# Two-layer transformer trunk with forgetting attention, latent attention and squared-ReLU FFNs

A Trainium2 kernel in Tile, and a series of changes to it. Each change is traced through the code, then its result is given.

The kernel keeps activations transposed, as eight [128, 512] tiles, and streams packed weights through `emit_piece`, which splits each piece into a high and a low part so that `three` can form an fp32-grade product from three float32r matmuls. Layer one runs forgetting attention over eight head pairs and a feed-forward block in four chunks; layer two runs latent attention over four pairs and a second feed-forward block, closed by a final norm. In `attention` each step's softmax is turned `SKEW = 3` steps later, while a `Filler` inserts projection work between the steps. TensorE writes eight PSUM banks shared by the tags `acc`, `sc` and `tp`; ScalarE and VectorE evacuate and split them, and GpSimd runs most Newton steps of the reciprocal square root. Tracked dependencies and the slot counts of each tag order all engines; no semaphore is written by hand.

## The inputs

The reference program's inputs, by name, type and shape:

~~~text
x: float32 [1, 512, 1024]
norm_mix_g: float32 [2, 1024]
norm_ffn_g: float32 [2, 1024]
fox_w_in: float32 [1, 1024, 3088]
fox_b_f: float32 [1, 16]
fox_w_out: float32 [1, 1024, 1024]
kv_norm_g: float32 [1024]
mla_w_kv_a: float32 [1024, 320]
mla_kv_a_norm_g: float32 [256]
mla_w_kv_b: float32 [256, 2048]
mla_w_q_a: float32 [1, 1024, 384]
mla_q_a_norm_g: float32 [1, 384]
mla_w_q_b: float32 [1, 384, 1536]
mla_w_out: float32 [1, 1024, 1024]
ffn_w_up: float32 [2, 1024, 4096]
ffn_w_down: float32 [2, 4096, 1024]
final_norm_g: float32 [1024]
~~~

## The kernel

This version passes the check below.

~~~python
import math
from contextlib import ExitStack
import numpy as np
import concourse.bass as bass
import concourse.tile as tile
from concourse import mybir
from concourse._compat import with_exitstack
from concourse.masks import make_identity
F32 = mybir.dt.float32
F32R = mybir.dt.float32r
I32 = mybir.dt.int32
AF = mybir.ActivationFunctionType
ALU = mybir.AluOpType
P = 128
D = 1024
S = 512
NB = S // P
KD = D // P
FH = 16
FHD = 64
MH = 8
NOPE = 128
ROPE = 64
KVR = 256
QR = 384
DFF = 4096
EPS = 1e-6
CLOSING = (1, 3, 4, 5, 6)
QK_SCALES = (FHD**-0.5, 1.0)
SKEW = 3
FILL1 = (12, 18)
FILL2 = (6, 6)
RP1 = 40
RP2 = 14
RSQRT_BITS = 0x5F3759DF
MASK = -3.0e38
NCH = DFF // D
V4_BEFORE = (5, 6)
def gain_columns():
    names = [("mix0", 8), ("ffn0", 8), ("kv", 8), ("mix1", 8), ("ffn1", 8), ("fin", 8), ("kva", 2), ("qa", 3), ("bf", 1)]
    at, out = 0, {}
    for n, w in names:
        out[n] = (at, w)
        at += w
    return out, at
GCOL, NG = gain_columns()
def pieces():
    out = [("f", 128)]
    out += [("qk", 1024)] * 2 + [("v", 1024)] * 4
    for p in range(1, FH // 2):
        out += [("v4", 1024)] * (2 * V4_BEFORE.count(p)) + [("qk", 1024)] * 2
    out += [("fo", 1024)] * 8
    out += [("ffn0", 1024)] * 64
    out += [("kva", 1024)] * 3
    out += [("qa", 1024)] * 3
    out += [("kvb_v", 1024), ("kvb_n", 1024)] + [("qb_r", 384), ("qb_n", 768)] * 2
    out += [("kvb_n", 1024), ("qb_r", 384), ("qb_n", 768), ("kvb_v", 1024), ("qb_r", 384), ("qb_n", 768)]
    out += [("mo", 1024)] * 8
    out += [("ffn1", 1024)] * 64
    return out
PIECES = pieces()
APART = [i for n in ("fo", "mo") for i in [j for j, p in enumerate(PIECES) if p[0] == n][3:5]]
OFFS = np.concatenate([[0], np.cumsum([P * w for _, w in PIECES])]).tolist()
ORDER = list(range(len(PIECES))) + list(range(len(PIECES) - KD, len(PIECES)))
@with_exitstack
def trunk(ctx: ExitStack, tc: tile.TileContext, xT, wts, gains, rope, out):
    nc = tc.nc
    const = ctx.enter_context(tc.tile_pool(name="const", bufs=1))
    wpool = ctx.enter_context(tc.tile_pool(name="wpool", bufs=3))
    rp = ctx.enter_context(tc.tile_pool(name="rp", bufs=RP1))
    tp_ = ctx.enter_context(tc.tile_pool(name="tmp", bufs=8))
    small = ctx.enter_context(tc.tile_pool(name="small", bufs=4))
    keep = ctx.enter_context(tc.tile_pool(name="keep", bufs=1, space=bass.MemoryType.DRAM))
    ps = ctx.enter_context(tc.tile_pool(name="ps", bufs=1, space=bass.MemoryType.PSUM))
    PSB = {"acc": 3, "sc": 2, "tp": 3}
    uid = [0]
    def nm(s):
        uid[0] += 1
        return f"{s}{uid[0]}"
    def bank(tag, shape=(P, S)):
        return ps.tile(list(shape), F32, tag=tag, name=nm(tag), bufs=PSB[tag])
    def rt(shape=(P, S)):
        return rp.tile(list(shape), F32R, tag="r", name=nm("r"))
    def tt(shape=(P, S)):
        return tp_.tile(list(shape), F32, tag="t", name=nm("t"))
    def f32(ap):
        return ap.bitcast(F32)
    mm = nc.tensor.matmul
    gsb = const.tile([P, NG], F32, name="gsb")
    nc.scalar.dma_start(gsb, gains)
    ident = const.tile([P, P], F32, name="ident")
    make_identity(nc, ident)
    ones = const.tile([P, 1], F32, name="ones")
    nc.vector.memset(ones, 1.0)
    warm = const.tile([P, 1], F32, name="warm")
    nc.scalar.copy(warm, ones)
    maskz = const.tile([P, S], F32, name="maskz")
    nc.gpsimd.memset(maskz, 0.0)
    nc.gpsimd.affine_select(
        out=maskz[:, S - P :], in_=maskz[:, S - P :], pattern=[[-1, P]], compare_op=ALU.is_ge, fill=MASK, base=0, channel_multiplier=1
    )
    def g(name, k=0):
        c = GCOL[name][0] + k
        return gsb[:, c : c + 1]
    def split(src, hi=None, lo=None):
        hi = rt() if hi is None else hi
        lo = rt() if lo is None else lo
        nc.scalar.copy(hi, src)
        nc.vector.tensor_tensor(lo, src, f32(hi), op=ALU.subtract)
        return hi, lo
    state = {"next": 0, "ready": {}}
    def emit_piece(n):
        i = ORDER[n]
        name, w = PIECES[i]
        raw = wpool.tile([P, 1024], F32, tag="raw", name=nm("raw"), bufs=2)
        nc.sync.dma_start(raw[:, :w], wts[OFFS[i] : OFFS[i] + P * w].rearrange("(p w) -> p w", p=P))
        if n in APART:
            his, los = [rt(), rt()], [rt(), rt()]
            for j in range(2):
                split(raw[:, j * S : (j + 1) * S], his[j], los[j])
            state["ready"][n] = [(his[k // 4][:, c], los[k // 4][:, c]) for k in range(KD) for c in [slice(k % 4 * P, k % 4 * P + P)]]
            return
        hi = wpool.tile([P, 1024], F32R, tag="whi", name=nm("whi"))
        lo = wpool.tile([P, 1024], F32R, tag="wlo", name=nm("wlo"))
        if name == "f":
            hv, lv = (t.rearrange("p (k c) -> p k c", c=P) for t in (hi, lo))
            rv = raw[:, :w].rearrange("p (k c) -> p k c", c=FH)
            nc.vector.memset(f32(hi), 0.0)
            nc.vector.memset(f32(lo), 0.0)
            nc.scalar.copy(hv[:, :, :FH], rv)
            nc.vector.tensor_tensor(lv[:, :, :FH], rv, f32(hv[:, :, :FH]), op=ALU.subtract)
        else:
            nc.scalar.copy(hi[:, :w], raw[:, :w])
            nc.vector.tensor_tensor(lo[:, :w], raw[:, :w], f32(hi[:, :w]), op=ALU.subtract)
        state["ready"][n] = (hi, lo)
    AHEAD = 1
    def piece(expect):
        n = state["next"]
        assert PIECES[ORDER[n]][0] == expect, (PIECES[ORDER[n]], expect)
        state["next"] += 1
        for j in range(n, min(n + 1 + AHEAD, len(ORDER))):
            if j not in state["ready"]:
                emit_piece(j)
        return state["ready"].pop(n)
    def three(dst, whi, wlo, xhi, xlo, start, stop, flip=False):
        if flip:
            mm(dst, xhi, whi, start=start, stop=False)
            mm(dst, xhi, wlo, start=False, stop=False)
            mm(dst, xlo, whi, start=False, stop=stop)
        else:
            mm(dst, whi, xhi, start=start, stop=False)
            mm(dst, whi, xlo, start=False, stop=False)
            mm(dst, wlo, xhi, start=False, stop=stop)
    def blocks(w, nk=KD, at=0):
        if isinstance(w, list):
            return w
        return [tuple(t[:, at + k * P : at + (k + 1) * P] for t in w) for k in range(nk)]
    def linear(dst, w, xs, nk=KD, at=0):
        for k, b in enumerate(blocks(w, nk, at)):
            three(dst, *b, *xs[k], k == 0, k == nk - 1)
    def scaled(x, gname, k):
        hi, lo = rt(), rt()
        nc.scalar.activation(out=hi, in_=x, func=AF.Copy, scale=g(gname, k))
        nc.vector.scalar_tensor_tensor(out=lo, in0=x, scalar=g(gname, k), in1=f32(hi), op0=ALU.mult, op1=ALU.subtract)
        return hi, lo
    def square_sum(acc, x, first, sq=None):
        if first:
            nc.scalar.activation(out=acc, in_=x, func=AF.Square)
        else:
            sq = tt(x.shape) if sq is None else sq
            nc.scalar.activation(out=sq, in_=x, func=AF.Square)
            nc.vector.tensor_tensor(acc, acc, sq, op=ALU.add)
    def rstd_of(acc, dim, mult=1.0, alone=False):
        nb = acc.shape[-1] // P
        ss = bank("tp", (P, nb))
        for tb in range(nb):
            mm(ss[:, tb : tb + 1], acc[:, tb * P : (tb + 1) * P], ones, start=True, stop=True)
        v, y, a = (small.tile([P, nb], F32, tag=f"rs{j}", name=nm("rs")) for j in range(3))
        nc.vector.tensor_scalar(v, ss, 1.0 / dim, EPS, op0=ALU.mult, op1=ALU.add)
        nc.vector.tensor_single_scalar(a.bitcast(I32), v.bitcast(I32), 1, op=ALU.arith_shift_right)
        nc.vector.tensor_scalar(y.bitcast(I32), a.bitcast(I32), -1, RSQRT_BITS, op0=ALU.mult, op1=ALU.add)
        for step in range(3):
            m = mult if step == 2 else 1.0
            if alone:
                nc.vector.tensor_tensor(a, y, y, op=ALU.mult)
                nc.vector.scalar_tensor_tensor(out=a, in0=a, scalar=-0.5 * m, in1=v, op0=ALU.mult, op1=ALU.mult)
                nc.vector.scalar_tensor_tensor(out=y, in0=a, scalar=1.5 * m, in1=y, op0=ALU.add, op1=ALU.mult)
            else:
                nc.gpsimd.tensor_tensor(a, y, y, op=ALU.mult)
                nc.gpsimd.tensor_tensor(a, a, v, op=ALU.mult)
                nc.gpsimd.tensor_scalar(a, a, -0.5 * m, 1.5 * m, op0=ALU.mult, op1=ALU.add)
                nc.gpsimd.tensor_tensor(y, a, y, op=ALU.mult)
        return y
    def along_tokens(r):
        nb = r.shape[-1]
        rb = bank("tp", (P, nb * P))
        for tb in range(nb):
            mm(rb[:, tb * P : (tb + 1) * P], r[:, tb : tb + 1].to_broadcast([P, P]), ident, start=True, stop=True)
        return rb
    def rstd_tile(r):
        rb = along_tokens(r)
        t = small.tile([P, S], F32, tag="rstd", name=nm("rstd"), bufs=2)
        nc.scalar.copy(t, rb)
        return t
    class Filler:
        def __init__(self):
            self.gens = []
            self.done = set()
        def add(self, key, gen):
            self.gens.append((key, gen))
        def run(self, n):
            while n > 0 and self.gens:
                key, gen = self.gens[0]
                c = next(gen, None)
                if c is None:
                    self.gens.pop(0)
                    self.done.add(key)
                else:
                    n -= c
        def until(self, key):
            while key not in self.done:
                self.run(1)
    def linear_gen(dst, w, xs, part=2):
        for k, b in enumerate(blocks(w)):
            three(dst, *b, *xs[k], k == 0, k == KD - 1)
            if (k + 1) % part == 0 and k + 1 < KD:
                yield 3 * part
    def soft_step(scs, n, biases):
        m, rs, r = (small.tile([P, 2], F32, tag=f"sm{j}", name=nm("sm"), bufs=4) for j in range(3))
        Ls = [tt(), tt()]
        for e in range(2):
            nc.vector.tensor_tensor_reduce(
                out=Ls[e][:, :n], in0=scs[e][:, :n], in1=biases[e], scale=-1.0, scalar=3.4e38, op0=ALU.add, op1=ALU.min, accum_out=m[:, e : e + 1]
            )
        for e in range(2):
            nc.scalar.activation(
                out=Ls[e][:, :n], in_=Ls[e][:, :n], func=AF.Exp, scale=-1.0, bias=m[:, e : e + 1], accum_out=rs[:, e : e + 1]
            )
        nc.vector.reciprocal(r, rs)
        for e in range(2):
            nc.vector.tensor_scalar_mul(Ls[e][:, :n], Ls[e][:, :n], r[:, e : e + 1])
        return Ls
    def turn_unit(L, i, pth, ptl):
        n = (i + 1) * P
        tp = bank("tp")
        for j in range(i + 1):
            nc.tensor.transpose(tp[:, j * P : (j + 1) * P], L[:, j * P : (j + 1) * P], ident)
        src = tp[:, :n].rearrange("p (j q) -> p j q", q=P)
        nc.scalar.copy(pth[:, i : 4 * i + 1 : 3, :], src)
        nc.vector.tensor_tensor(ptl[:, i : 4 * i + 1 : 3, :], src, f32(pth[:, i : 4 * i + 1 : 3, :]), op=ALU.subtract)
    def attention(pairs, apool, start, scores, values, fill, per_step, out_gen):
        bufs = {}
        def turn(st, e):
            p, i, Ls = st
            if (p, e) not in bufs:
                bufs[p, e] = [apool.tile([P, 13, P], F32R, tag=t, name=nm(t), bufs=3) for t in ("pth", "ptl")]
            turn_unit(Ls[e], i, *bufs[p, e])
        steps = [(p, i) for p in range(pairs) for i in range(NB - 1, -1, -1)]
        ready = {}
        for n in range(len(steps) + SKEW + 1):
            if n < len(steps):
                p, i = steps[n]
                if i == NB - 1:
                    start(p)
                ready[n] = (p, i, soft_step(*scores(p, i)))
            elif n == len(steps):
                fill.add("out2", out_gen(["sc"] * 2))
            m = n - SKEW
            st = ready.pop(m, None)
            done = (m - 1) // NB if m > 0 and m % NB == 0 else None
            if done is not None:
                values(done, 0, *bufs.pop((done, 0)))
            if st:
                turn(st, 0)
            if done is not None:
                fill.run(per_step[1] if n < len(steps) else 6)
                values(done, 1, *bufs.pop((done, 1)))
            if st:
                turn(st, 1)
            if n < len(steps):
                fill.run(per_step[0])
    def out_begin(name, tags, outs, ready, part):
        mine = [(bank(t), blocks(piece(name))) for t in tags]
        outs += mine
        for ks in ((0, 2), (2, 4), (4, 6), (6, 7)):
            for pp, w in mine:
                for k in range(*ks):
                    while ready() <= k:
                        yield 1000
                    three(pp, *w[k], *part(k), k == 0, False)
                yield 3 * (ks[1] - ks[0])
    ctxs = []
    with ExitStack() as fx:
        vpool = fx.enter_context(tc.tile_pool(name="fox_v", bufs=12))
        apool = fx.enter_context(tc.tile_pool(name="fox_a", bufs=2))
        dpool = fx.enter_context(tc.tile_pool(name="fox_d", bufs=1, space=bass.MemoryType.DRAM))
        xs = [tt() for _ in range(KD)]
        for k in range(KD):
            nc.sync.dma_start(xs[k], xT[:, k, :])
            if k == 0:
                emit_piece(0)
            if k == 3:
                emit_piece(1)
        h = [scaled(xs[k], "mix0", k) for k in range(KD)]
        fps = bank("acc")
        linear(fps, piece("f"), h)
        acc = xs[0]
        for k in range(KD):
            square_sum(acc, xs[k], k == 0, xs[k])
        qk = {}
        qk_ps = []
        for _ in range(2):
            qk_ps.append(bank("acc"))
            linear(qk_ps[-1], piece("qk"), h)
            if len(qk_ps) == 1:
                r = rstd_of(acc, D)
        rstd = rstd_tile(r)
        def qk_parts(pp, scale):
            t = tt()
            nc.vector.scalar_tensor_tensor(out=t, in0=pp, scalar=scale, in1=rstd, op0=ALU.mult, op1=ALU.mult)
            return split(t)
        def proj(p):
            res = []
            for scale in QK_SCALES:
                pp = bank("acc")
                yield from linear_gen(pp, piece("qk"), h)
                res.append(qk_parts(pp, scale))
                qk[p] = res
                yield 6
        v2 = {}
        def value_parts(q, tb, src):
            vt = vpool.tile([P, 4, 2, FHD], F32R, tag="v", name=nm("v"))
            src = src.rearrange("p (h d) -> p h d", d=FHD)
            nc.scalar.activation(out=vt[:, :, 0, :], in_=src, func=AF.Copy, scale=r[:, tb : tb + 1])
            nc.vector.scalar_tensor_tensor(
                out=vt[:, :, 1, :], in0=src, scalar=r[:, tb : tb + 1], in1=f32(vt[:, :, 0, :]), op0=ALU.mult, op1=ALU.subtract
            )
            v2[q, tb] = vt
        def forget_sums():
            z, e = tt(), tt()
            z, e = z[:FH], e[:FH]
            nc.vector.tensor_tensor(z, fps[:FH], rstd[:FH], op=ALU.mult)
            nc.vector.tensor_scalar_add(z, z, gsb[:FH, GCOL["bf"][0] : GCOL["bf"][0] + 1])
            nc.scalar.activation(out=e, in_=z, func=AF.Abs)
            nc.scalar.activation(out=e, in_=e, func=AF.Exp, scale=-1.0)
            nc.vector.tensor_scalar_add(e, e, 1.0)
            nc.scalar.activation(out=e, in_=e, func=AF.Ln)
            cur = tt()[:FH]
            nc.vector.scalar_tensor_tensor(out=cur, in0=z, scalar=0.0, in1=e, op0=ALU.min, op1=ALU.subtract)
            nc.vector.tensor_scalar_mul(cur, cur, -1.0)
            d = 1
            while d < S:
                nxt = tt()[:FH]
                nc.vector.tensor_copy(nxt[:, :d], cur[:, :d])
                nc.vector.tensor_tensor(nxt[:, d:], cur[:, d:], cur[:, : S - d], op=ALU.add)
                cur, d = nxt, 2 * d
            csc = dpool.tile([FH, S], F32, name="csc")
            nc.sync.dma_start(csc, cur)
            return csc
        accs = [bank(t) for t in ("sc", "sc", "tp", "tp")]
        for kp in range(4):
            whi, wlo = piece("v")
            for tb in range(NB):
                for k2 in range(2):
                    k = kp * 2 + k2
                    c = slice(k2 * S, (k2 + 1) * S)
                    t = slice(tb * P, (tb + 1) * P)
                    three(accs[tb], whi[:, c], wlo[:, c], h[k][0][:, t], h[k][1][:, t], k == 0, k == KD - 1, flip=True)
            if kp == 0:
                qk[0] = [qk_parts(pp, scale) for pp, scale in zip(qk_ps, QK_SCALES)]
                csc = forget_sums()
        for tb in range(NB):
            for q in range(2):
                value_parts(q, tb, accs[tb][:, q * 256 : (q + 1) * 256])
        def v4_gen(q):
            ws = [piece("v4"), piece("v4")]
            for tb in range(NB):
                pp = bank("acc")[:, :256]
                t = slice(tb * P, (tb + 1) * P)
                for k in range(KD):
                    whi, wlo = ws[k // 4]
                    c = slice(k % 4 * 256, k % 4 * 256 + 256)
                    three(pp, whi[:, c], wlo[:, c], h[k][0][:, t], h[k][1][:, t], k == 0, k == KD - 1, flip=True)
                    if k == 3:
                        yield 6
                value_parts(q, tb, pp)
                yield 6
        nbs = {}
        def start(p):
            if p:
                fill.until(("qk", p))
            for q in (p, p + 1):
                if q < FH // 2 and q not in nbs:
                    nb = apool.tile([P, 2, S], F32, tag="nb", name=nm("nb"))
                    nc.sync.dma_start(nb, csc[2 * q : 2 * q + 2, :].partition_broadcast(P))
                    nbs[q] = nb
        def scores(p, i):
            n = (i + 1) * P
            q = slice(i * P, n)
            (qh, ql), (kh, kl) = qk[p]
            scs = [bank("sc"), bank("sc")]
            for a, b2, st, sp in ((qh, kh, True, False), (qh, kl, False, False), (ql, kh, False, True)):
                for e in range(2):
                    rows = slice(e * FHD, (e + 1) * FHD)
                    mm(scs[e][:, :n], a[rows, q], b2[rows, :n], start=st, stop=sp)
            nb = nbs[p]
            mask = maskz[:, S - P :].unsqueeze(1).to_broadcast([P, 2, P])
            nc.vector.tensor_tensor(nb[:, :, q], nb[:, :, q], mask, op=ALU.add)
            return scs, n, [nb[:, e, :n] for e in range(2)]
        def values(p, e, pth, ptl):
            if p >= 4:
                fill.until(("v4", 2 + (p - 4) // 2))
            if e == 0:
                ctxs.append(rt())
            cs = f32(ctxs[p])
            hd = 2 * p + e
            cx = bank("tp")
            for j in range(NB):
                w = v2[hd // 4, j][:, hd % 4].rearrange("p a d -> p (a d)")
                mm(cx[:, j * P :], w, pth[:, 4 * j : 3 * j + 4, :], start=j == 0, stop=False)
                mm(cx[:, j * P :], w, ptl[:, 4 * j : 3 * j + 4, :], start=False, stop=j == NB - 1)
            own = slice(e * FHD, (e + 1) * FHD)
            oth = slice((1 - e) * FHD, (2 - e) * FHD)
            nc.scalar.copy(cs[own], cx[oth])
            nc.vector.tensor_tensor(cs[own], cs[own], cx[own], op=ALU.add)
            whole[0] += e
        whole = [0]
        parts = {}
        def split_ctx(p):
            parts[p] = split(f32(ctxs[p]))
        outs = []
        fill = Filler()
        for p in range(1, FH // 2):
            for q in range(2):
                if V4_BEFORE[q] == p:
                    fill.add(("v4", q + 2), v4_gen(q + 2))
            fill.add(("qk", p), proj(p))
        def ctx_part(k):
            if k not in parts:
                split_ctx(k)
            return parts[k]
        def out_gen(tags):
            return out_begin("fo", tags, outs, lambda: whole[0], ctx_part)
        fill.add("out", out_gen(["acc"] * 3))
        fill.run(12)
        attention(FH // 2, apool, start, scores, values, fill, FILL1, out_gen)
        fill.until("out2")
        split_ctx(FH // 2 - 1)
    def out_proj(name, ctxs, res, outs):
        acc = tt()
        for f in range(KD):
            xf = xpool.tile([P, S], F32, tag=f"x{f}", name=nm("x"))
            nc.sync.dma_start(xf, res[:, f, :])
            if f < len(outs):
                op, w = outs[f]
                three(op, *w[KD - 1], *ctxs[KD - 1], False, True)
            else:
                op = bank("acc")
                linear(op, piece(name), ctxs)
            nc.vector.tensor_tensor(xf, xf, op, op=ALU.add)
            square_sum(acc, xf, f == 0)
            x.append(xf)
        return acc
    rp2 = ctx.enter_context(tc.tile_pool(name="rp2", bufs=RP2))
    def rt2():
        return rp2.tile([P, S], F32R, tag="r2", name=nm("r2"))
    xstack = ExitStack()
    xpool = xstack.enter_context(tc.tile_pool(name="xres0", bufs=1))
    x = []
    acc = out_proj("fo", [parts[k] for k in range(KD)], xT, outs)
    def ffn(acc, gname, wname, halves=False):
        h = [scaled(x[k], gname, k) for k in range(KD)]
        tags = ["acc", "acc", "acc", "sc", "sc", "tp", "tp"]
        n = 0
        rs = rstd = None
        for c in range(NCH):
            s = []
            ups = []
            for f in range(KD):
                up = bank(tags[n % len(tags)])
                n += 1
                linear(up, piece(wname), h)
                ups.append(up)
                if c == 0 and f < 2:
                    if f == 0:
                        rs = rstd_of(acc, D)
                    else:
                        rstd = rstd_tile(rs)
                    continue
                for up in ups:
                    t, s32 = tt(), tt()
                    nc.vector.scalar_tensor_tensor(out=t, in0=up, scalar=0.0, in1=rstd, op0=ALU.max, op1=ALU.mult)
                    sh, sl = rt2(), rt()
                    nc.scalar.activation(out=sh, in_=t, func=AF.Square)
                    nc.scalar.activation(out=s32, in_=t, func=AF.Square)
                    nc.vector.tensor_tensor(sl, s32, f32(sh), op=ALU.subtract)
                    s.append((sh, sl))
                ups = []
            last = c == NCH - 1
            if last:
                acc2 = tt()
            closing = []
            for t in [slice(0, S // 2), slice(S // 2, S)] if last and halves else [slice(0, S)]:
                for f in range(KD):
                    dn = bank(tags[n % len(tags)])[:, t]
                    n += 1
                    linear(dn, piece(wname), [(hi[:, t], lo[:, t]) for hi, lo in s])
                    nc.vector.tensor_tensor(x[f][:, t], x[f][:, t], dn, op=ALU.add)
                    if last:
                        square_sum(acc2[:, t], x[f][:, t], f == 0)
                    if closing and f in CLOSING:
                        next(closing[0], None)
                if last and halves:
                    closing.append(finish(acc2, t))
            for c in closing:
                for _ in c:
                    pass
        return acc2
    def finish(acc, t):
        n = t.stop - t.start
        rs = rstd_of(acc[:, t], D, alone=t.stop == S)
        yield
        rb = along_tokens(rs)
        for f in range(0, KD, 2):
            o = tt([P, 2, n])
            for j in range(2):
                nc.vector.scalar_tensor_tensor(
                    out=o[:, j, :], in0=x[f + j][:, t], scalar=g("fin", f + j), in1=rb, op0=ALU.mult, op1=ALU.mult
                )
            q = (nc.sync, nc.scalar)[f // 2 % 2] if t.stop == S else nc.gpsimd
            q.dma_start(out[:, f : f + 2, t], o)
            yield
    acc = ffn(acc, "ffn0", "ffn0")
    xkeep = keep.tile([P, KD, S], F32, name="xkeep")
    for k in range(KD):
        nc.sync.dma_start(xkeep[:, k, :], x[k])
    hk = [scaled(x[k], "kv", k) for k in range(KD)]
    hm = [scaled(x[k], "mix1", k) for k in range(KD)]
    xstack.close()
    ctxs = []
    with ExitStack() as mx:
        apool = mx.enter_context(tc.tile_pool(name="mla_a", bufs=3))
        cpool = mx.enter_context(tc.tile_pool(name="mla_c", bufs=1))
        cost = cpool.tile([P, S], F32, name="cost")
        sint = cpool.tile([P, S], F32, name="sint")
        nc.sync.dma_start(cost, rope[0])
        nc.sync.dma_start(sint, rope[1])
        def turned(t):
            o = tt()
            for b in range(4):
                nc.scalar.copy(o[b * 32 : (b + 1) * 32], t[(b ^ 1) * 32 : (b ^ 1) * 32 + 32])
            return o
        def roped(t):
            o = turned(t)
            a = tt()
            nc.vector.tensor_tensor(a, t, cost, op=ALU.mult)
            nc.vector.tensor_tensor(o, o, sint, op=ALU.mult)
            nc.vector.tensor_tensor(a, a, o, op=ALU.add)
            return split(a)
        banks = iter(["acc", "sc", "sc", "tp", "tp", "acc"])
        def down(name, hs):
            pp = bank(next(banks))
            linear(pp, piece(name), hs)
            return pp
        def evac(src):
            t = tt()
            nc.vector.tensor_tensor(t, src, rstd, op=ALU.mult)
            return t
        def squares(blks):
            accl = tt()
            for b, t in enumerate(blks):
                square_sum(accl, t, b == 0)
            return accl
        def normed(blks, rs, gname):
            res = []
            for b, t in enumerate(blks):
                nc.vector.scalar_tensor_tensor(out=t, in0=t, scalar=g(gname, b), in1=rs, op0=ALU.mult, op1=ALU.mult)
                res.append(split(t, rt2(), rt2()))
            return res
        kv_ps = [down("kva", hk)]
        rs = rstd_of(acc, D)
        kv_ps.append(down("kva", hk))
        rstd = rstd_tile(rs)
        kr_ps = down("kva", hk)
        kv_t = [evac(t) for t in kv_ps]
        kv_acc = squares(kv_t)
        q_ps = [down("qa", hm)]
        krh, krl = roped(evac(kr_ps))
        rs = rstd_of(kv_acc, KVR)
        q_ps.append(down("qa", hm))
        ckv = normed(kv_t, rstd_tile(rs), "kva")
        q_t = [evac(t) for t in q_ps]
        q_ps = down("qa", hm)
        q_t.append(evac(q_ps))
        q_acc = squares(q_t)
        scale = float((NOPE + ROPE) ** -0.5)
        vh, kn, qn, qr = {}, {}, {}, {}
        def v_gen(half):
            whi, wlo = piece("kvb_v")
            for tb in range(NB):
                vp = bank("acc")
                t = slice(tb * P, (tb + 1) * P)
                for k in range(2):
                    c = slice(k * S, (k + 1) * S)
                    three(vp, whi[:, c], wlo[:, c], ckv[k][0][:, t], ckv[k][1][:, t], k == 0, k == 1, flip=True)
                vh[half, tb] = split(vp)
                yield 6
        def kn_gen(half):
            w = piece("kvb_n")
            for hd in range(4):
                kp_ = bank("acc")
                linear(kp_, w, ckv, nk=2, at=hd * 2 * P)
                kn[half * 4 + hd] = split(kp_)
                yield 6
        def q_gen(p):
            qp = bank("acc")
            linear(qp, piece("qb_r"), cq, nk=3)
            qr[p] = roped(qp)
            yield 9
            qw = piece("qb_n")
            for e in range(2):
                qp = bank("acc")
                linear(qp, qw, cq, nk=3, at=e * 3 * P)
                qn[2 * p + e] = split(qp)
                yield 9
        def scores(p, i):
            n = (i + 1) * P
            q = slice(i * P, n)
            scs = [bank("sc"), bank("sc")]
            qrh, qrl = qr[p]
            for e in range(2):
                a, b2 = qn[2 * p + e], kn[2 * p + e]
                three(scs[e][:, :n], a[0][:, q], a[1][:, q], b2[0][:, :n], b2[1][:, :n], True, False)
            for a, b2, sp in ((qrh, krh, False), (qrh, krl, False), (qrl, krh, True)):
                for e in range(2):
                    rows = slice(e * ROPE, (e + 1) * ROPE)
                    mm(scs[e][:, :n], a[rows, q], b2[rows, :n], start=False, stop=sp)
            return scs, n, [maskz[:, S - n :]] * 2
        def values(p, e, pth, ptl):
            hd = 2 * p + e
            cx = bank("tp")
            for j in range(NB):
                c = slice((hd % 4) * P, (hd % 4 + 1) * P)
                wh, wl = (v[:, c] for v in vh[hd // 4, j])
                mv = slice(4 * j, 3 * j + 4)
                three(cx[:, j * P :], wh, wl, pth[:, mv, :], ptl[:, mv, :], j == 0, j == NB - 1)
            ctxs.append(split(cx, rt2(), rt()))
        outs = []
        fill = Filler()
        fill.add("v0", v_gen(0))
        fill.add("kn0", kn_gen(0))
        fill.add("q0", q_gen(0))
        fill.add("q1", q_gen(1))
        fill.add("kn1", kn_gen(1))
        fill.add("q2", q_gen(2))
        fill.add("v1", v_gen(1))
        fill.add("q3", q_gen(3))
        def out_gen(tags):
            return out_begin("mo", tags, outs, lambda: len(ctxs), lambda k: ctxs[k])
        fill.add("out", out_gen(["acc"] * 3))
        fill.run(6)
        rs = rstd_of(q_acc, QR, scale)
        fill.until("v0")
        cq = normed(q_t, rstd_tile(rs), "qa")
        fill.until("q0")
        attention(MH // 2, apool, lambda p: fill.until(f"q{p}"), scores, values, fill, FILL2, out_gen)
        fill.until("out2")
    xpool = ctx.enter_context(tc.tile_pool(name="xres1", bufs=1))
    x = []
    acc = out_proj("mo", ctxs, xkeep, outs)
    ffn(acc, "ffn1", "ffn1", halves=True)
    assert state["next"] == len(ORDER)
def _blk(w, cols):
    a = w[:, cols]
    return a.reshape(a.shape[0] // P, P, a.shape[1]).transpose(1, 0, 2)
def _cols(w, lo, n):
    return _blk(w, slice(lo, lo + n))
def _pack(i):
    W = FH * FHD
    parts = []
    fw = i["fox_w_in"][0]
    parts.append(_cols(fw, 3 * W, FH))
    parts += [_cols(fw, 0, P), _cols(fw, W, P)]
    b = _cols(fw, 2 * W, S)
    parts += [b[:, 2 * kp : 2 * kp + 2] for kp in range(4)]
    for p in range(1, 8):
        for q in range(2):
            if V4_BEFORE[q] == p:
                b = _cols(fw, 2 * W + (q + 2) * 256, 256)
                parts += [b[:, :4], b[:, 4:]]
        parts += [_cols(fw, p * P, P), _cols(fw, W + p * P, P)]
    parts += [_cols(i["fox_w_out"][0], f * P, P) for f in range(8)]
    def ffn(layer):
        up, dn = i["ffn_w_up"][layer], i["ffn_w_down"][layer]
        for c in range(NCH):
            for f in range(KD):
                yield _cols(up, c * D + f * P, P)
            for f in range(KD):
                yield _cols(dn[c * D : (c + 1) * D], f * P, P)
    parts += list(ffn(0))
    ka = i["mla_w_kv_a"]
    parts += [_cols(ka, 0, P), _cols(ka, P, P)]
    r = _cols(ka, KVR, ROPE)
    parts.append(np.concatenate([r, r], axis=2))
    parts += [_cols(i["mla_w_q_a"][0], b * P, P) for b in range(3)]
    kb = i["mla_w_kv_b"].reshape(KVR, MH, 2, NOPE)
    v = kb[:, :, 1].reshape(KVR, MH * NOPE)
    qb = i["mla_w_q_b"][0].reshape(QR, MH, NOPE + ROPE)
    vs = [_cols(v, half * S, S) for half in range(2)]
    ns = [np.concatenate([_blk(kb[:, h, 0], slice(None)) for h in range(4 * half, 4 * half + 4)], axis=1) for half in range(2)]
    qs = []
    for p in range(4):
        qs.append(_blk(qb[:, 2 * p : 2 * p + 2, NOPE:].reshape(QR, 2 * ROPE), slice(None)))
        qs.append(np.concatenate([_blk(qb[:, 2 * p + e, :NOPE], slice(None)) for e in range(2)], axis=1))
    parts += [vs[0], ns[0]] + qs[:4] + [ns[1]] + qs[4:6] + [vs[1]] + qs[6:]
    parts += [_cols(i["mla_w_out"][0], f * P, P) for f in range(8)]
    parts += list(ffn(1))
    assert [x.size // P for x in parts] == [w for _, w in PIECES]
    return np.concatenate([np.ascontiguousarray(x).reshape(-1) for x in parts])
def _gains(i):
    out = np.zeros((P, NG), np.float32)
    def put(name, vec):
        c, w = GCOL[name]
        out[:, c : c + w] = vec.reshape(w, P).T
    put("mix0", i["norm_mix_g"][0])
    put("mix1", i["norm_mix_g"][1])
    put("ffn0", i["norm_ffn_g"][0])
    put("ffn1", i["norm_ffn_g"][1])
    put("kv", i["kv_norm_g"])
    put("fin", i["final_norm_g"])
    put("kva", i["mla_kv_a_norm_g"])
    put("qa", i["mla_q_a_norm_g"][0])
    out[:FH, GCOL["bf"][0]] = i["fox_b_f"][0]
    return out
def _rope():
    inv = (np.float32(1.0) / np.float32(10000.0) ** (np.arange(0, ROPE, 2, dtype=np.float32) / np.float32(ROPE))).astype(np.float32)
    ang = np.arange(S, dtype=np.float32)[None, :] * inv[:, None]
    c, s = np.cos(ang), np.sin(ang)
    return np.stack([np.concatenate([c, c, c, c]), np.concatenate([-s, s, -s, s])]).astype(np.float32)
def kernel(**inputs):
    import concourse.bacc as _bacc
    from concourse.bass_utils import run_bass_kernel_spmd as _run
    i = {k: np.asarray(v) for k, v in inputs.items()}
    arrays = {
        "xT": np.ascontiguousarray(i["x"][0].T.reshape(KD, P, S).transpose(1, 0, 2)),
        "wts": _pack(i),
        "gains": _gains(i),
        "rope": _rope(),
    }
    nc = _bacc.Bacc("TRN2", target_bir_lowering=False, num_devices=1)
    args = [nc.dram_tensor(n, a.shape, mybir.dt.from_np(a.dtype), kind="ExternalInput").ap() for n, a in arrays.items()]
    args.append(nc.dram_tensor("outT", (P, KD, S), F32, kind="ExternalOutput").ap())
    with tile.TileContext(nc) as tc:
        trunk(tc, *args)
    r = _run(nc, [arrays], core_ids=[0])
    o = r.results[0]["outT"]
    return np.ascontiguousarray(o.transpose(1, 0, 2).reshape(D, S).T)[None]
~~~

## The check

Each version is built for the chip and then run in the instruction-level simulator with its race detector on. The run must end, and the outputs must be finite and agree with the reference within bounds. A version can fail by a data race (a PSUM bank conflict among them), a semaphore race, a deadlock, NaN or inf, wrong values, a read of memory that it has not written, or a refusal by the build. The simulator fills memory that was never written with NaN and refuses most reads of bytes that still belong to an earlier tile. Tile gives a tile its slot at its first write; tiles of one tag take their slots in the order in which the code first writes them, while other ready work may be reordered; a deadlock over slots is found when the kernel is built.

## Change 1, to the kernel above

~~~diff
--- before.py
+++ after.py
@@ -178,18 +178,12 @@
         v, y, a = (small.tile([P, nb], F32, tag=f"rs{j}", name=nm("rs")) for j in range(3))
         nc.vector.tensor_scalar(v, ss, 1.0 / dim, EPS, op0=ALU.mult, op1=ALU.add)
         nc.vector.tensor_single_scalar(a.bitcast(I32), v.bitcast(I32), 1, op=ALU.arith_shift_right)
-        nc.vector.tensor_scalar(y.bitcast(I32), a.bitcast(I32), -1, RSQRT_BITS, op0=ALU.mult, op1=ALU.add)
+        nc.gpsimd.tensor_scalar(y.bitcast(I32), a.bitcast(I32), -1, RSQRT_BITS, op0=ALU.mult, op1=ALU.add)
         for step in range(3):
             m = mult if step == 2 else 1.0
-            if alone:
-                nc.vector.tensor_tensor(a, y, y, op=ALU.mult)
-                nc.vector.scalar_tensor_tensor(out=a, in0=a, scalar=-0.5 * m, in1=v, op0=ALU.mult, op1=ALU.mult)
-                nc.vector.scalar_tensor_tensor(out=y, in0=a, scalar=1.5 * m, in1=y, op0=ALU.add, op1=ALU.mult)
-            else:
-                nc.gpsimd.tensor_tensor(a, y, y, op=ALU.mult)
-                nc.gpsimd.tensor_tensor(a, a, v, op=ALU.mult)
-                nc.gpsimd.tensor_scalar(a, a, -0.5 * m, 1.5 * m, op0=ALU.mult, op1=ALU.add)
-                nc.gpsimd.tensor_tensor(y, a, y, op=ALU.mult)
+            nc.gpsimd.tensor_tensor(a, y, y, op=ALU.mult)
+            nc.gpsimd.scalar_tensor_tensor(out=a, in0=a, scalar=-0.5 * m, in1=v, op0=ALU.mult, op1=ALU.mult)
+            nc.gpsimd.scalar_tensor_tensor(out=y, in0=a, scalar=1.5 * m, in1=y, op0=ALU.add, op1=ALU.mult)
         return y
     def along_tokens(r):
         nb = r.shape[-1]
~~~

The Newton steps of `rstd_of`, with the integer step that seeds `y`, now all run on `nc.gpsimd` in one three-instruction form, and the `alone` branch is gone. Two things are to be checked: whether `nc.gpsimd` accepts `scalar_tensor_tensor` on the `v`, `y` and `a` tiles, and whether the `nc.gpsimd.tensor_scalar` on `y.bitcast(I32)` yields a seed from which three steps converge.

`rstd_of` now issues, in each of three steps, one `nc.gpsimd.tensor_tensor` and two `nc.gpsimd.scalar_tensor_tensor`. In the version it starts from, every `scalar_tensor_tensor` stands on `nc.vector`, in `scaled`, `qk_parts`, `value_parts`, `forget_sums`, `normed`, `ffn`, `finish` and the `alone` branch, and the removed `nc.gpsimd` branch built the same polynomial from `tensor_tensor` and `tensor_scalar`. Only the Vector engine has this instruction, and small SBUF operands such as `v`, `y` and `a` do not change that. Pool does not accept it.

The seed is `RSQRT_BITS` minus `a`. The Trainium skill, GPSIMD Engine Reference, says the ordinary elementwise path computes in fp32; rounding integers near 2^30 costs under 200 units of 2^23, about 2e-5. Three steps reduce a few percent to about 2e-3, 5e-6 and 4e-11, so the seed would serve.

The first call is `r = rstd_of(acc, D)`. At `step` 0 the line with `scalar=-0.5 * m, in1=v` asks Pool for an instruction it lacks, and the program cannot be built.

Verdict: the build refuses it.

Result: the version was refused by the build.

~~~text
ValueError: I-244: Engine Pool is invalid for TensorScalarPtr instruction. Must be DVE. A scalar_tensor_tensor runs only on the Vector engine (DVE), and the compiler refuses the program. Use nc.vector.scalar_tensor_tensor
  line 748, in kernel: trunk(tc, *args)
  line 310, in trunk: r = rstd_of(acc, D)
  line 185, in rstd_of: nc.gpsimd.scalar_tensor_tensor(out=a, in0=a, scalar=-0.5 * m, in1=v, op0=ALU.mult, op1=ALU.mult)
~~~

## Change 2, to the kernel above

~~~diff
--- before.py
+++ after.py
@@ -25,17 +25,16 @@
 QR = 384
 DFF = 4096
 EPS = 1e-6
-CLOSING = (1, 3, 4, 5, 6)
 QK_SCALES = (FHD**-0.5, 1.0)
 SKEW = 3
-FILL1 = (12, 18)
-FILL2 = (6, 6)
+FILL1 = (12, 12)
+FILL2 = (9, 6)
 RP1 = 40
 RP2 = 14
 RSQRT_BITS = 0x5F3759DF
 MASK = -3.0e38
 NCH = DFF // D
-V4_BEFORE = (5, 6)
+V4_BEFORE = (6, 7)
 def gain_columns():
     names = [("mix0", 8), ("ffn0", 8), ("kv", 8), ("mix1", 8), ("ffn1", 8), ("fin", 8), ("kva", 2), ("qa", 3), ("bf", 1)]
     at, out = 0, {}
@@ -53,8 +52,8 @@
     out += [("ffn0", 1024)] * 64
     out += [("kva", 1024)] * 3
     out += [("qa", 1024)] * 3
-    out += [("kvb_v", 1024), ("kvb_n", 1024)] + [("qb_r", 384), ("qb_n", 768)] * 2
-    out += [("kvb_n", 1024), ("qb_r", 384), ("qb_n", 768), ("kvb_v", 1024), ("qb_r", 384), ("qb_n", 768)]
+    out += [("kvb_v", 1024), ("kvb_n", 1024)] + [("qb_n", 768), ("qb_r", 384)] * 2
+    out += [("kvb_n", 1024), ("qb_n", 768), ("qb_r", 384), ("kvb_v", 1024), ("qb_n", 768), ("qb_r", 384)]
     out += [("mo", 1024)] * 8
     out += [("ffn1", 1024)] * 64
     return out
@@ -170,7 +169,7 @@
             sq = tt(x.shape) if sq is None else sq
             nc.scalar.activation(out=sq, in_=x, func=AF.Square)
             nc.vector.tensor_tensor(acc, acc, sq, op=ALU.add)
-    def rstd_of(acc, dim, mult=1.0, alone=False):
+    def rstd_of(acc, dim, mult=1.0):
         nb = acc.shape[-1] // P
         ss = bank("tp", (P, nb))
         for tb in range(nb):
@@ -178,18 +177,12 @@
         v, y, a = (small.tile([P, nb], F32, tag=f"rs{j}", name=nm("rs")) for j in range(3))
         nc.vector.tensor_scalar(v, ss, 1.0 / dim, EPS, op0=ALU.mult, op1=ALU.add)
         nc.vector.tensor_single_scalar(a.bitcast(I32), v.bitcast(I32), 1, op=ALU.arith_shift_right)
-        nc.vector.tensor_scalar(y.bitcast(I32), a.bitcast(I32), -1, RSQRT_BITS, op0=ALU.mult, op1=ALU.add)
+        nc.gpsimd.tensor_scalar(y.bitcast(I32), a.bitcast(I32), -1, RSQRT_BITS, op0=ALU.mult, op1=ALU.add)
         for step in range(3):
             m = mult if step == 2 else 1.0
-            if alone:
-                nc.vector.tensor_tensor(a, y, y, op=ALU.mult)
-                nc.vector.scalar_tensor_tensor(out=a, in0=a, scalar=-0.5 * m, in1=v, op0=ALU.mult, op1=ALU.mult)
-                nc.vector.scalar_tensor_tensor(out=y, in0=a, scalar=1.5 * m, in1=y, op0=ALU.add, op1=ALU.mult)
-            else:
-                nc.gpsimd.tensor_tensor(a, y, y, op=ALU.mult)
-                nc.gpsimd.tensor_tensor(a, a, v, op=ALU.mult)
-                nc.gpsimd.tensor_scalar(a, a, -0.5 * m, 1.5 * m, op0=ALU.mult, op1=ALU.add)
-                nc.gpsimd.tensor_tensor(y, a, y, op=ALU.mult)
+            nc.gpsimd.tensor_tensor(a, y, y, op=ALU.mult)
+            nc.gpsimd.scalar_tensor_tensor(out=a, in0=a, scalar=-0.5 * m, in1=v, op0=ALU.mult, op1=ALU.mult)
+            nc.gpsimd.scalar_tensor_tensor(out=y, in0=a, scalar=1.5 * m, in1=y, op0=ALU.add, op1=ALU.mult)
         return y
     def along_tokens(r):
         nb = r.shape[-1]
@@ -238,7 +231,7 @@
             )
         nc.vector.reciprocal(r, rs)
         for e in range(2):
-            nc.vector.tensor_scalar_mul(Ls[e][:, :n], Ls[e][:, :n], r[:, e : e + 1])
+            (nc.scalar.mul if e else nc.vector.tensor_scalar_mul)(Ls[e][:, :n], Ls[e][:, :n], r[:, e : e + 1])
         return Ls
     def turn_unit(L, i, pth, ptl):
         n = (i + 1) * P
@@ -273,12 +266,11 @@
             if st:
                 turn(st, 0)
             if done is not None:
-                fill.run(per_step[1] if n < len(steps) else 6)
+                fill.run(per_step[1])
                 values(done, 1, *bufs.pop((done, 1)))
             if st:
                 turn(st, 1)
-            if n < len(steps):
-                fill.run(per_step[0])
+            fill.run(per_step[0])
     def out_begin(name, tags, outs, ready, part):
         mine = [(bank(t), blocks(piece(name))) for t in tags]
         outs += mine
@@ -508,7 +500,7 @@
                     nc.vector.tensor_tensor(x[f][:, t], x[f][:, t], dn, op=ALU.add)
                     if last:
                         square_sum(acc2[:, t], x[f][:, t], f == 0)
-                    if closing and f in CLOSING:
+                    if closing and f in (1, 3):
                         next(closing[0], None)
                 if last and halves:
                     closing.append(finish(acc2, t))
@@ -518,7 +510,7 @@
         return acc2
     def finish(acc, t):
         n = t.stop - t.start
-        rs = rstd_of(acc[:, t], D, alone=t.stop == S)
+        rs = rstd_of(acc[:, t], D)
         yield
         rb = along_tokens(rs)
         for f in range(0, KD, 2):
@@ -529,7 +521,6 @@
                 )
             q = (nc.sync, nc.scalar)[f // 2 % 2] if t.stop == S else nc.gpsimd
             q.dma_start(out[:, f : f + 2, t], o)
-            yield
     acc = ffn(acc, "ffn0", "ffn0")
     xkeep = keep.tile([P, KD, S], F32, name="xkeep")
     for k in range(KD):
@@ -548,7 +539,7 @@
         def turned(t):
             o = tt()
             for b in range(4):
-                nc.scalar.copy(o[b * 32 : (b + 1) * 32], t[(b ^ 1) * 32 : (b ^ 1) * 32 + 32])
+                nc.gpsimd.dma_start(o[b * 32 : (b + 1) * 32], t[(b ^ 1) * 32 : (b ^ 1) * 32 + 32])
             return o
         def roped(t):
             o = turned(t)
@@ -613,16 +604,18 @@
                 kn[half * 4 + hd] = split(kp_)
                 yield 6
         def q_gen(p):
-            qp = bank("acc")
-            linear(qp, piece("qb_r"), cq, nk=3)
-            qr[p] = roped(qp)
-            yield 9
             qw = piece("qb_n")
             for e in range(2):
                 qp = bank("acc")
                 linear(qp, qw, cq, nk=3, at=e * 3 * P)
                 qn[2 * p + e] = split(qp)
                 yield 9
+            qp = bank("acc")
+            linear(qp, piece("qb_r"), cq, nk=3)
+            qraw = tt()
+            nc.scalar.copy(qraw, qp)
+            qr[p] = roped(qraw)
+            yield 9
         def scores(p, i):
             n = (i + 1) * P
             q = slice(i * P, n)
@@ -710,8 +703,8 @@
     ns = [np.concatenate([_blk(kb[:, h, 0], slice(None)) for h in range(4 * half, 4 * half + 4)], axis=1) for half in range(2)]
     qs = []
     for p in range(4):
+        qs.append(np.concatenate([_blk(qb[:, 2 * p + e, :NOPE], slice(None)) for e in range(2)], axis=1))
         qs.append(_blk(qb[:, 2 * p : 2 * p + 2, NOPE:].reshape(QR, 2 * ROPE), slice(None)))
-        qs.append(np.concatenate([_blk(qb[:, 2 * p + e, :NOPE], slice(None)) for e in range(2)], axis=1))
     parts += [vs[0], ns[0]] + qs[:4] + [ns[1]] + qs[4:6] + [vs[1]] + qs[6:]
     parts += [_cols(i["mla_w_out"][0], f * P, P) for f in range(8)]
     parts += list(ffn(1))
~~~

Filler pacing, `V4_BEFORE` and the `qb_n`/`qb_r` order change, `turned` uses DMAs, `rstd_of` runs its Newton steps on `nc.gpsimd`, one softmax scaling goes to `nc.scalar`, and `finish` yields once. Two things are to be checked: whether `qraw`, `o` and `a` always get `t` slots beside the live `Ls` tiles, and whether `nc.gpsimd` accepts the `scalar_tensor_tensor` calls in `rstd_of`.

`Ls`, `qraw`, `o` and `a` all carry tag `t`, whose pool has `bufs=8`. `m = n - SKEW` turns a step three steps late, so after a step's `turn` calls three steps keep six `Ls` tiles. In `roped(qraw)` the write of `a` still reads `qraw`, and `o` still waits for `sint`, so `a` is a ninth claim and must wait for a `turn_unit` that stands later in the code. Slots are handed out when the instructions are scheduled, on leaving the `with` block in `kernel`, after all of `trunk` has been traced.

The tracing first takes `piece("f")` and `piece("qk")`, which match the unchanged head of `PIECES`, and then reaches `r = rstd_of(acc, D)`. There `nc.gpsimd.tensor_scalar` and `nc.gpsimd.tensor_tensor` are Pool instructions. The next line, `nc.gpsimd.scalar_tensor_tensor(out=a, in0=a, scalar=-0.5 * m, in1=v, ...)`, names an instruction that only the Vector engine has.

This is step 0 of the first call, in the first attention's section, long before `q_gen` runs. The build ends there, and the slot count is never tested.

Verdict: the build refuses it.

Result: the version was refused by the build.

~~~text
ValueError: I-244: Engine Pool is invalid for TensorScalarPtr instruction. Must be DVE. A scalar_tensor_tensor runs only on the Vector engine (DVE), and the compiler refuses the program. Use nc.vector.scalar_tensor_tensor
  line 747, in kernel: trunk(tc, *args)
  line 308, in trunk: r = rstd_of(acc, D)
  line 184, in rstd_of: nc.gpsimd.scalar_tensor_tensor(out=a, in0=a, scalar=-0.5 * m, in1=v, op0=ALU.mult, op1=ALU.mult)
~~~

## Change 3, to the kernel above

~~~diff
--- before.py
+++ after.py
@@ -125,8 +125,8 @@
         if name == "f":
             hv, lv = (t.rearrange("p (k c) -> p k c", c=P) for t in (hi, lo))
             rv = raw[:, :w].rearrange("p (k c) -> p k c", c=FH)
-            nc.vector.memset(f32(hi), 0.0)
-            nc.vector.memset(f32(lo), 0.0)
+            nc.gpsimd.memset(f32(hi), 0.0)
+            nc.gpsimd.memset(f32(lo), 0.0)
             nc.scalar.copy(hv[:, :, :FH], rv)
             nc.vector.tensor_tensor(lv[:, :, :FH], rv, f32(hv[:, :, :FH]), op=ALU.subtract)
         else:
@@ -518,7 +518,7 @@
         return acc2
     def finish(acc, t):
         n = t.stop - t.start
-        rs = rstd_of(acc[:, t], D, alone=t.stop == S)
+        rs = rstd_of(acc[:, t], D)
         yield
         rb = along_tokens(rs)
         for f in range(0, KD, 2):
~~~

The two memsets that clear `hi` and `lo` for the `f` piece move from `nc.vector` to `nc.gpsimd`, and `finish` always takes the `nc.gpsimd` branch of `rstd_of`. Two things are to be checked: whether the writes to `hv[:, :, :FH]` and `lv[:, :, :FH]` are ordered after those memsets, and whether the `nc.gpsimd` branch gives the second half of `acc2` the same `rs`.

`nc.gpsimd.memset(f32(hi), 0.0)` writes all 1024 columns of `hi`, and its twin those of `lo`. `nc.scalar.copy(hv[:, :, :FH], rv)` then writes 16 of every 128 columns, and `nc.vector.tensor_tensor` reads these and writes the same columns of `lv`. The views share the tiles, so Pool to ScalarE, Pool to VectorE and ScalarE to VectorE are tracked overlaps, and each is ordered. `linear(fps, piece("f"), h)` reads 16 data and 112 zero columns per block and so follows both writers of each tile. The order holds.

For the second half `acc[:, t]` has 256 columns, so `nb` is 2. The PSUM tile `ss` is read only by `nc.vector.tensor_scalar`; GpSimd cannot touch PSUM (the Trainium skill, PSUM — Partial Sum Buffer), and its four instructions name only `v`, `y` and `a` in SBUF. With `mult=1.0` both branches compute y·(1.5 − 0.5·v·y²), and scaling by −0.5 is exact at either point, so `rs` is the same. `along_tokens(rs)` reads `y` behind the last Pool write.

Verdict: it passes the check.

Result: the version passed the check.

## Change 4, to the kernel above

~~~diff
--- before.py
+++ after.py
@@ -25,11 +25,10 @@
 QR = 384
 DFF = 4096
 EPS = 1e-6
-CLOSING = (1, 3, 4, 5, 6)
 QK_SCALES = (FHD**-0.5, 1.0)
 SKEW = 3
-FILL1 = (12, 18)
-FILL2 = (6, 6)
+FILL1 = (12, 12)
+FILL2 = (9, 6)
 RP1 = 40
 RP2 = 14
 RSQRT_BITS = 0x5F3759DF
@@ -178,18 +177,12 @@
         v, y, a = (small.tile([P, nb], F32, tag=f"rs{j}", name=nm("rs")) for j in range(3))
         nc.vector.tensor_scalar(v, ss, 1.0 / dim, EPS, op0=ALU.mult, op1=ALU.add)
         nc.vector.tensor_single_scalar(a.bitcast(I32), v.bitcast(I32), 1, op=ALU.arith_shift_right)
-        nc.vector.tensor_scalar(y.bitcast(I32), a.bitcast(I32), -1, RSQRT_BITS, op0=ALU.mult, op1=ALU.add)
+        nc.gpsimd.tensor_scalar(y.bitcast(I32), a.bitcast(I32), -1, RSQRT_BITS, op0=ALU.mult, op1=ALU.add)
         for step in range(3):
             m = mult if step == 2 else 1.0
-            if alone:
-                nc.vector.tensor_tensor(a, y, y, op=ALU.mult)
-                nc.vector.scalar_tensor_tensor(out=a, in0=a, scalar=-0.5 * m, in1=v, op0=ALU.mult, op1=ALU.mult)
-                nc.vector.scalar_tensor_tensor(out=y, in0=a, scalar=1.5 * m, in1=y, op0=ALU.add, op1=ALU.mult)
-            else:
-                nc.gpsimd.tensor_tensor(a, y, y, op=ALU.mult)
-                nc.gpsimd.tensor_tensor(a, a, v, op=ALU.mult)
-                nc.gpsimd.tensor_scalar(a, a, -0.5 * m, 1.5 * m, op0=ALU.mult, op1=ALU.add)
-                nc.gpsimd.tensor_tensor(y, a, y, op=ALU.mult)
+            nc.gpsimd.tensor_tensor(a, y, y, op=ALU.mult)
+            nc.gpsimd.scalar_tensor_tensor(out=a, in0=a, scalar=-0.5 * m, in1=v, op0=ALU.mult, op1=ALU.mult)
+            nc.gpsimd.scalar_tensor_tensor(out=y, in0=a, scalar=1.5 * m, in1=y, op0=ALU.add, op1=ALU.mult)
         return y
     def along_tokens(r):
         nb = r.shape[-1]
@@ -508,7 +501,7 @@
                     nc.vector.tensor_tensor(x[f][:, t], x[f][:, t], dn, op=ALU.add)
                     if last:
                         square_sum(acc2[:, t], x[f][:, t], f == 0)
-                    if closing and f in CLOSING:
+                    if closing and f in (1, 3):
                         next(closing[0], None)
                 if last and halves:
                     closing.append(finish(acc2, t))
@@ -529,7 +522,6 @@
                 )
             q = (nc.sync, nc.scalar)[f // 2 % 2] if t.stop == S else nc.gpsimd
             q.dma_start(out[:, f : f + 2, t], o)
-            yield
     acc = ffn(acc, "ffn0", "ffn0")
     xkeep = keep.tile([P, KD, S], F32, name="xkeep")
     for k in range(KD):
~~~

The Newton steps of `rstd_of` move wholly to `nc.gpsimd`, `FILL1` and `FILL2` are re-paced, and `finish` yields only once, being advanced at `f in (1, 3)`. Two things are to be checked: whether the `rt` and `rt2` tiles written under the new `FILL2` pacing always find slots that earlier readers can free, and whether `nc.gpsimd` accepts `scalar_tensor_tensor` with these operands.

Tag `r` has `RP1 = 40` slots and tag `r2` has `RP2 = 14`. In the latent attention `v_gen` makes 16 `r` tiles, `kn_gen` 16 and `q_gen` 24, together 56; `ckv` and `cq` take ten `r2` tiles, and eight `values` calls take one more each. Both tags recycle slots, and `FILL2 = (9, 6)` moves the points at which the generators first write theirs, while `fill.until(f"q{p}")` still puts each `q_gen` ahead of its `scores`. Those slots are dealt out when the traced program is scheduled, on leaving the `with` block in `kernel`.

Tracing comes before that, and `rstd_of` is first called at `r = rstd_of(acc, D)`, after one `qk` projection. The operands `v`, `y` and `a` are [128, 4] fp32 tiles in SBUF. `nc.gpsimd.tensor_scalar` and `nc.gpsimd.tensor_tensor` are instructions that Pool has. `scalar_tensor_tensor` belongs to the Vector engine alone; elsewhere in this kernel it is only ever called on `nc.vector`.

The call with `scalar=-0.5 * m, in1=v` at step 0 therefore has no Pool form. The build stops there, before any pacing takes effect.

Verdict: the build refuses it.

Result: the version was refused by the build.

~~~text
ValueError: I-244: Engine Pool is invalid for TensorScalarPtr instruction. Must be DVE. A scalar_tensor_tensor runs only on the Vector engine (DVE), and the compiler refuses the program. Use nc.vector.scalar_tensor_tensor
  line 746, in kernel: trunk(tc, *args)
  line 309, in trunk: r = rstd_of(acc, D)
  line 184, in rstd_of: nc.gpsimd.scalar_tensor_tensor(out=a, in0=a, scalar=-0.5 * m, in1=v, op0=ALU.mult, op1=ALU.mult)
~~~

## Change 5, to the kernel above

~~~diff
--- before.py
+++ after.py
@@ -329,7 +329,7 @@
                 yield 6
         v2 = {}
         def value_parts(q, tb, src):
-            vt = vpool.tile([P, 4, 2, FHD], F32R, tag="v", name=nm("v"))
+            vt = vpool.tile([P, 4, 2, FHD], F32R, tag=f"v{q}{tb}", name=nm("v"))
             src = src.rearrange("p (h d) -> p h d", d=FHD)
             nc.scalar.activation(out=vt[:, :, 0, :], in_=src, func=AF.Copy, scale=r[:, tb : tb + 1])
             nc.vector.scalar_tensor_tensor(
@@ -490,7 +490,7 @@
                 for up in ups:
                     t, s32 = tt(), tt()
                     nc.vector.scalar_tensor_tensor(out=t, in0=up, scalar=0.0, in1=rstd, op0=ALU.max, op1=ALU.mult)
-                    sh, sl = rt2(), rt()
+                    sh, sl = rt2(), rt() if c else rt2()
                     nc.scalar.activation(out=sh, in_=t, func=AF.Square)
                     nc.scalar.activation(out=s32, in_=t, func=AF.Square)
                     nc.vector.tensor_tensor(sl, s32, f32(sh), op=ALU.subtract)
@@ -508,7 +508,7 @@
                     nc.vector.tensor_tensor(x[f][:, t], x[f][:, t], dn, op=ALU.add)
                     if last:
                         square_sum(acc2[:, t], x[f][:, t], f == 0)
-                    if closing and f in CLOSING:
+                    if closing and f in (1, 3):
                         next(closing[0], None)
                 if last and halves:
                     closing.append(finish(acc2, t))
~~~

Each `vt` tile gets its own tag in `vpool`, the `sl` tiles of the first FFN chunk come from `rt2` instead of `rt`, and inside the loop over `f`, `finish` is advanced only at `f in (1, 3)`. Two things are to be checked: whether `vpool`, with its `bufs=12` and one tag per `q` and `tb`, fits in SBUF, and whether `RP2` slots hold every `sh` and `sl` live together at `c == 0`.

A `vt` tile is [128, 4, 2, 64] in four-byte elements: 512 × 4 = 2 KiB per partition. `value_parts` runs for `q` 0 to 3 and `tb` 0 to 3, so `f"v{q}{tb}"` names 16 tags, and `vpool` gives each tag its own `bufs=12` slots. That is 16 × 12 × 2 = 384 KiB per partition, where the single tag `v` took 24. A partition has 224 KiB (the Trainium skill, SBUF — State Buffer), and `rp` alone already holds 40 × 2 = 80. The pool `fox_v` cannot be placed.

At `c == 0` eight pairs `sh, sl` make 16 `r2` tiles against `RP2 = 14`. The fifteenth, `sh` of the last pair, waits for a slot of an earlier pair, which all eight `dn` products read. The fourth `dn` needs a `whi` slot, of which there are three; these are held by products whose block `k` 7 reads that missing `sh`. The circle closes: a second fault, a deadlock.

Slots are dealt out in scheduling, after the pools have received their space, so the build is refused over `fox_v` first.

Verdict: the build refuses it.

Result: the version was refused by the build.

~~~text
ValueError: Not enough space for pool "fox_v" with 384 kb per partition, max_allocated=0 in MemoryType.SB. There was 72.3125 kb per partition left
  Pool allocated at kernel.py:294
  line 754, in kernel: trunk(tc, *args)
~~~
